# A change to a kernel

A Trainium2 kernel in raw Bass. Each change is traced through the code before it is run; then its result is given, and at the end why.

## The inputs

From the reference program:

~~~python
D_MODEL = 1024
BATCH = 1
SEQ = 1024
DEPTH = 1
DEC_BATCH = 8
DEC_SEQ = 1
PAST_LEN = 2048
PAGE_SIZE = 128
HEAD_DIM = 64
GLA_HEADS = 4
GLA_LOWRANK = 16
GLA_TAU = 16.0
GLA_CHUNK = 64
NSA_HEADS = 8
NSA_KV_HEADS = 2
NSA_GROUP = NSA_HEADS // NSA_KV_HEADS
CMP_BLOCK = 32
CMP_STRIDE = 16
CMP_HIDDEN = 64
SEL_BLOCK = 64
SEL_RATIO = SEL_BLOCK // CMP_STRIDE
SEL_TOPK = 16
WINDOW = 512
NSA_QBLOCK = 128
FORCE_SCORE = 1.0e4
MLSTM_HEADS = 4
MLSTM_CHUNK = 64
CONV_WIDTH = 4
D_FF = 4 * D_MODEL
EPS = 1e-6
GLA_W = GLA_HEADS * HEAD_DIM
NSA_W = NSA_HEADS * HEAD_DIM
KV_W = NSA_KV_HEADS * HEAD_DIM
MLSTM_W = MLSTM_HEADS * HEAD_DIM
MIX_W = GLA_W + NSA_W + MLSTM_W
IN_SPLITS = (GLA_W, GLA_W, GLA_W, GLA_W, GLA_LOWRANK,
             NSA_W, KV_W, KV_W, KV_W, KV_W, KV_W, KV_W, 3 * NSA_HEADS,
             MLSTM_W, MLSTM_W, MLSTM_HEADS, MLSTM_HEADS, MLSTM_W)
IN_W = sum(IN_SPLITS)
kernel_name = 'hybrid_gla_nsa_mlstm_step'
~~~

The reference program's inputs, by name, type and shape:

~~~text
x_prompt: float32 [1, 1024, 1024]
x_sample: float32 [8, 1, 1024]
cache_nsa_kv: float32 [1, 160, 128, 4, 2, 64]
cache_nsa_win: float32 [1, 8, 512, 2, 2, 64]
state_gla: float32 [1, 8, 4, 64, 64]
state_mlstm_c: float32 [1, 8, 4, 64, 64]
state_mlstm_n: float32 [1, 8, 4, 64]
state_mlstm_m: float32 [1, 8, 4]
state_mlstm_conv: float32 [1, 8, 3, 256]
page_table: int32 [8, 16]
norm1_g: float32 [1, 1024]
w_in: float32 [1, 1024, 3120]
gla_a_w: float32 [1, 16, 256]
gla_a_b: float32 [1, 256]
gla_norm_g: float32 [1, 64]
nsa_qk_g: float32 [1, 4, 64]
nsa_gate_b: float32 [1, 24]
cmp_pe: float32 [1, 2, 32, 64]
cmp_w1: float32 [1, 2, 32, 64, 64]
cmp_b1: float32 [1, 2, 64]
cmp_w2: float32 [1, 2, 64, 64]
cmp_b2: float32 [1, 2, 64]
ml_conv_w: float32 [1, 4, 256]
ml_conv_b: float32 [1, 256]
ml_wq: float32 [1, 4, 64, 64]
ml_wk: float32 [1, 4, 64, 64]
ml_gate_b: float32 [1, 2, 4]
ml_norm_g: float32 [1, 64]
ml_skip: float32 [1, 256]
w_out: float32 [1, 1024, 1024]
norm2_g: float32 [1, 1024]
w_up: float32 [1, 1024, 4096]
w_down: float32 [1, 4096, 1024]
~~~

## The kernel

This version passes the check below. Parts that the changes do not touch are left out, as marked.

~~~python
import math
import concourse.bass as bass
from concourse import mybir
from contextlib import ExitStack
F32 = mybir.dt.float32
F32R = mybir.dt.float32r
U32 = mybir.dt.uint32
I32 = mybir.dt.int32
ACT = mybir.ActivationFunctionType
ALU = mybir.AluOpType
AX = mybir.AxisListType
ds = bass.ds
P = 128
D = 1024
T = 1024
NS = 8
TT = T + NS
NT = 3
TC = TT // NT
KD = D // P
TQ = T // P
# ... lines 22 to 28 left out
def semaphores(nc, ctx, stage, also=()):
    held = list(also)
    def give_back():
        nc.clear_and_free_semaphores(held)
        nc.all_engine_barrier()
    ctx.callback(give_back)
    def sem(name):
        held.append(nc.alloc_semaphore(f"{stage}_{name}"))
        return held[-1]
    return sem
# ... lines 39 to 43 left out
        last = nc.tensor.matmul(out, wL, mH, start=False, stop=stop and k == n - 1)
    return last
GQ, GK, GV, GR, GA = 0, 256, 512, 768, 1024
NQ, NG, MU, MV, MI, MF, MO = 1040, 2320, 2344, 2600, 2856, 2860, 2864
# ... lines 48 to 50 left out
NB = T // 16 - 1
# ... lines 52 to 54 left out
COLUMNS = (None, MU, MU + P, GQ, GQ + P, NQ + 4 * P, NQ + 5 * P, NQ + 7 * P, NQ + 9 * P, NQ + 6 * P, NQ + 8 * P,
# ... lines 56 to 58 left out
def project_and_prepare(nc, io, keep):
    x_p = io["x_prompt"].rearrange("b t d -> (b t) d")
    x_s = io["x_sample"].rearrange("b t d -> (b t) d")
    w_in = io["w_in"].rearrange("l d n -> (l d) n").rearrange("(k p) n -> p k n", p=P)
    xTd = io["xT"].rearrange("(k p) t -> p k t", p=P)
    zT, zS = io["zT"], io["zS"]
# ... lines 65 to 71 left out
    whole = lambda s: seq(s, 2) + 1
    ring = lambda s: 0 if s == 0 else (s - 2) % 4
    cols = [slice(third * TC, (third + 1) * TC) for third in range(NT)]
    with ExitStack() as ctx:
        sb = lambda n, s, d=F32: ctx.enter_context(nc.sbuf_tensor(n, s, d))
        sem = semaphores(nc, ctx, "project")
# ... lines 78 to 81 left out
        zb = sb("zb", [P, 4, TT])
# ... lines 83 to 92 left out
        A, B, C, V, E = (hold[:, at:at + n] for at, n in ((HOLD_A, 6912), (HOLD_B, 2080), (HOLD_C, 2048), (HOLD_D, 4096), (HOLD_E, 4128)))
# ... lines 94 to 107 left out
        w1 = V[:, :].rearrange("p (s a r b e) -> p s a r b e", s=2, a=2, r=8, b=2)
        qk_at = [V[:, n * T:(n + 1) * T] for n in (0, 2, 0, 1)] + [qt[:, n, 0:T] for n in range(2)]
        Z = [ctx.enter_context(nc.psum_tensor(f"pz{i}", [P, 512], F32)) for i in range(3)]
        L = [ctx.enter_context(nc.psum_tensor(f"pl{i}", [P, 512], F32)) for i in range(3)]
# ... lines 112 to 118 left out
        z_done, z_copied, z_stored, gates_stored = sem("z_done"), sem("z_copied"), [sem(f"z_stored{i}") for i in range(4)], sem("gates_stored")
# ... lines 120 to 131 left out
        q_stored = [sem(f"q_stored{n}") for n in range(6)]
        w1_stored, qk_high, qk_low = sem("w1_stored"), sem("qk_high"), sem("qk_low")
        qk_low_at = lambda n: V[:, (2 * n + 1) * T:(2 * n + 2) * T] if n < 2 else zb[:, ring(n + 9), 0:T]
        RAW0 = 16 * len(GATES)
        SMALL = 16 * 14
        with nc.Block() as block:
# ... lines 138 to 166 left out
            def _(sp):
                def load_weights(s):
                    sp.wait_ge(wL_ready, s)
                    sp.dma_start(raw[:, :, :], w_in[:, :, COLUMNS[s]:COLUMNS[s] + P]).then_inc(raw_in, 16)
                def store_x(t):
                    n = P if t < TQ else NS
                    sp.wait_ge(xt_copied, 2 * t + 2)
# ... lines 174 to 185 stand in the diff
                sp.wait_ge(set_ready, 1)
                for at, n, to in GATES:
                    sp.dma_start(raw[:, :, to:to + n], w_in[:, :, at:at + n]).then_inc(raw_in, 16)
                for t in range(3, TQ + 1):
                    n, src = (P, x_p[t * P:(t + 1) * P, :]) if t < TQ else (NS, x_s[:, :])
                    sp.wait_ge(xt_done, t - 2)
                    sp.wait_ge(ss_ready, t - 2)
                    sp.dma_start(xin[0:n, t % 3, :], src).then_inc(x_in[t % 3], 16)
# ... lines 194 to 269 left out
                for s in range(19, 25):
# ... lines 271 to 276 left out
                    if s == 22:
                        sp.wait_ge(n_copied, 35)
                        sp.dma_start(zS[:, GV:GV + 256], zsb[:, 0:256]).then_inc(zs_stored, 16)
# ... lines 280 to 288 stand in the diff
                pe.wait_ge(const_ready, 3)
# ... lines 290 to 305 left out
                def product(s, third):
# ... lines 307 to 313 left out
                    split_product(nc, Z[n % 3][:, 0:TC], [(winH[:, s % 2, k, :], winL[:, s % 2, k, :]) for k in range(KD)],
                                  [(hH[:, k, cols[third]], hL[:, k, cols[third]]) for k in range(KD)]).then_inc(z_done, 1)
# ... lines 316 to 517 left out
            def _(act):
# ... lines 519 to 543 left out
                def high_weights(s):
                    act.wait_ge(raw_in, RAW0 + 16 * s)
                    if s >= 2:
                        act.wait_ge(z_done, whole(s - 2))
# ... lines 548 to 554 stand in the diff
                    for third in range(NT):
                        act.wait_ge(la_done, hp * NT + third + 1)
                        nc.scalar.activation(t1[:, cols[third]], L[third][:, 0:TC], ACT.Abs, bias=ab[:, hp:hp + 1]).then_inc(ls_abs, 1)
# ... lines 558 to 564 left out
                def first_out(b, dst, col):
                    nc.scalar.activation(dst[:, 0:4, col:col + P], taken(b)[:, :].rearrange("p (i d) -> p i d", i=4), ACT.Copy).then_inc(n_copied, 1)
                def rest_out(b, dst, col, decoded):
# ... lines 568 to 574 left out
                def mlstm_out(idx):
                    for third in range(NT):
                        act.wait_ge(mqk_done, idx * NT + third + 1)
                        nc.scalar.activation(mqk[:, idx, cols[third]], L[third][:, 0:TC], ACT.Copy,
                                             scale=1.0 if idx < 2 else HD ** -0.5).then_inc(mqk_copied, 1)
# ... lines 580 to 584 left out
                def square(n, s):
# ... lines 586 to 588 left out
                    nc.scalar.activation(qt[:, n % 2, :], zb[:, ring(s), :], ACT.Square).then_inc(sq_ready, 1)
                def high_qk(n):
                    act.wait_ge(qn_ready, n + 1)
# ... lines 592 to 598 stand in the diff
                        act.wait_ge(ssq_done, 3 * n + third + 1)
                        nc.scalar.activation(qt[:, n % 2, cols[third]], L[third][:, 0:TC], ACT.Sqrt,
# ... lines 601 to 616 left out
                act.dma_start(zT[MI:MI + 4, :], zb[64:68, 0, :]).then_inc(gates_stored, 16)
                act.dma_start(zT[MF:MF + 4, :], zb[96:100, 0, :]).then_inc(gates_stored, 16)
                high_weights(3)
                act.wait_ge(small_in, SMALL)
                nc.scalar.activation(ngs, zb[32:56, 0, :], ACT.Sigmoid, bias=ngb[:, :]).then_inc(gates_ready, 1)
# ... lines 622 to 670 left out
                kv = L[2][0:64, 0:2 * NB].rearrange("p (h n) -> p h n", h=2)
# ... lines 672 to 717 left out
                high_weights(17)
# ... lines 719 to 725 stand in the diff
                    high_weights(s)
                    if n == 0:
# ... lines 728 to 734 stand in the diff
                    high_weights(s)
# ... lines 736 to 740 left out
            def _(dve):
# ... lines 742 to 749 left out
                def gained(t):
# ... lines 751 to 754 left out
                    nc.vector.tensor_tensor(hc[:, t % 2, :, 0:n], xTr[t % 7][:, :, 0:n],
                                            g1[:, :].unsqueeze(2).broadcast_to([P, KD, n]), ALU.mult).then_inc(hc_ready, 1)
# ... lines 757 to 766 left out
                def scale_z(s, third):
# ... lines 768 to 771 left out
                    dst = um[:, s - 1, 3 + third * TC:3 + (third + 1) * TC] if s in (1, 2) else zb[:, ring(s), cols[third]]
# ... lines 773 to 960 left out
                normal(1, 10, 2)
# ... lines 962 to 973 stand in the diff
                    scale_z(s, 1)
                    normal(s - 11, s - 2, 1)
                    scale_z(s, 2)
                    low_weights(s + 2)
# ... lines 978 to 984 stand in the diff
                        dve.wait_ge(z_stored[ring(s)], 32)
# ... lines 986 to 992 left out
FULL, WIN, CMP = 1, 2, 0
FIRST_TILE = lambda i, branch: 0 if branch == FULL else max(0, i - 4)
TILES = lambda i, branch: i + 1 if branch == FULL else min(i + 1, 5)
HEAD_TILES = TQ + 5
TILE_ORDER = [(i, kv) for i in range(TQ) for kv in range(2)]
# ... lines 998 to 1004 stand in the diff
        self.units, self.tile_units, self.tile_at = [], [0], []
        self.steps, self.step_at, self.bank, self.freed = [], [0], [], []
        self.groups, self.tile_end = [], []
        self.step_of, self.pm_at = {}, {}
        last_user = [-1] * 4
        ring = 0
        for t, (i, kv) in enumerate(TILE_ORDER):
            for heads in ((0, 1), (2, 3)):
                u = len(self.units)
                self.units.append((i, kv, heads))
                self.tile_at.append(t)
                steps = [(u, CMP, (0, 1, 2, 3))] if heads[0] == 0 else []
# ... lines 1017 to 1019 left out
                for step in steps:
# ... lines 1021 to 1030 left out
                    ring = (ring + wide) % 4
# ... lines 1032 to 1039 left out
        at = 0
# ... lines 1041 to 1046 left out
        wanted, after = [0] * len(self.steps), float(len(self.groups))
# ... lines 1048 to 1052 left out
        for s, (u, branch, heads) in enumerate(self.steps):
# ... lines 1054 to 1074 left out
    def scores_of_block(self, i):
        last = max(t for t, tile in enumerate(TILE_ORDER) if tile[0] == i)
        return self.step_at[self.tile_units[last + 1]]
# ... lines 1078 to 1082 left out
NPAGE = 16
DEC_LOADS = 6 + 4 * NS + NPAGE
def load_decode(sp, io, at, loaded):
    q2, ksn, kwn, v_new, gates, gbias, pages = (at[k] for k in ("q2", "ksn", "kwn", "v_new", "gates", "gbias", "pages"))
    for p in range(NPAGE):
        sp.dma_start(pages[p * 8:p * 8 + 8, :], io["page_table"][:, p:p + 1].rearrange("s a -> a s").broadcast_to([8, NS])).then_inc(loaded, 16)
    for h in range(2):
        rows = slice(h * 64, h * 64 + 64)
        sp.dma_start(q2[rows, :, :], io["qkT"][h * 256:h * 256 + 256, :].rearrange("(g d) s -> d g s", d=64)).then_inc(loaded, 16)
# ... lines 1092 to 1100 left out
def attend_prompt(nc, io, keep, at_dec):
    ident, nat, gnat, kcmp, vcmp, oT = (keep[k] for k in ("ident", "rows_nat", "gates_nat", "kcmpT", "vcmp", "nsaT"))
    sched = Schedule()
# ... lines 1104 to 1120 stand in the diff
        cden, crs = sb("cden", [P, 4, 4]), sb("crs", [P, 2, 4])
        S = ctx.enter_context(nc.psum_tensor("pS", [P, 4 * 512], F32))
        PT = [ctx.enter_context(nc.psum_tensor(f"pT{i}", [P, 512], F32)) for i in range(2)]
# ... lines 1124 to 1130 stand in the diff
            sem("s_done"), sem("nm_ready"), sem("p_ready"), sem("scaled"), sem("rs_ready"), sem("win_scaled"), sem("pt_done"), sem("copied_a"), sem("copied_v"),
            sem("pv_done"), sem("o_used"))
        upper, lower = slice(0, 64), slice(64, P)
        halves = (upper, lower)
        def weights_of(u, h, branch):
            at = sched.pm_at[u, h, branch]
            w = 1 if branch == CMP else TILES(sched.units[u][0], branch)
            part, at = (pm[0], at) if at < PM_SPLIT else (pm[1], at - PM_SPLIT)
            return part[:, at * P:(at + w) * P]
        with nc.Block() as block:
            @block.gpsimd
            def _(pool):
                nc.gpsimd.memset(masks_at[:, :, :], 0.0).then_inc(masks, 1)
                nc.gpsimd.iota(off[:, :], pattern=[[0, 1]], base=0, channel_multiplier=1).then_inc(off_ready, 1)
# ... lines 1145 to 1153 left out
                def scale_sliding(s):
                    u, branch, heads = sched.steps[s]
                    i, kv, own = sched.units[u]
                    pool.wait_ge(rs_ready, sched.win_at[s])
                    for h in heads:
                        gate = (kv * 4 + h) * 3 + WIN
# ... lines 1160 to 1166 stand in the diff
            def _(sp):
                def load_q(n):
# ... lines 1169 to 1183 stand in the diff
                for n in range(NQS, len(KEY_PARTS) - 1):
                    load_keys(n)
                for n in range(NQS, TQ):
                    load_q(n)
                load_decode(sp, io, at_dec, dec_in)
                sp.wait_ge(dec_in, 16 * DEC_LOADS)
            @block.tensor
            def _(pe):
                pe.wait_ge(masks_r, 1)
                pe.wait_ge(c_split, 1)
                def score(s):
                    u, branch, heads = sched.steps[s]
                    i, kv, _ = sched.units[u]
                    bank = S[:, sched.bank[s] * 512:]
# ... lines 1198 to 1207 stand in the diff
                        nc.tensor.matmul(bank[:, 0:4 * P], ident_r[:, :], cmask_r[:, i, :].unsqueeze(1).broadcast_to([P, 4, P]),
                                         start=True, stop=False)
                        for h in range(4):
                            q = qb[:, kv * 4 + h, :]
                            nc.tensor.matmul(bank[:, h * P:(h + 1) * P], q, cHL[:, kv, :], start=False, stop=False)
                            last = nc.tensor.matmul(bank[:, h * P:(h + 1) * P], q, cLH[:, kv, :], start=False, stop=h == 3)
                        last.then_inc(s_done, 1)
                        return
                    nk, k0 = TILES(i, branch), FIRST_TILE(i, branch)
                    keys = kv if branch == FULL else kv + 2
                    if i == 0:
                        nc.tensor.matmul(bank[:, 0:len(heads) * P], ident_r[:, :], diag_r[:, :].unsqueeze(1).broadcast_to([P, len(heads), P]),
# ... lines 1220 to 1227 stand in the diff
                        q = qb[:, kv * 4 + h, :]
                        mine = bank[:, at_head * nk * P:]
                        for b in range(0, nk, 4):
# ... lines 1231 to 1239 stand in the diff
                    last.then_inc(s_done, 1)
                def turn(n):
# ... lines 1242 to 1249 left out
                    for k, (h, branch, c) in enumerate(tiles):
                        last = nc.tensor.transpose(bank[:, k * P:(k + 1) * P], weights_of(u, h, branch)[:, c * P:(c + 1) * P], ident[:, :])
                    last.then_inc(pt_done, 1)
                def weigh(n):
                    u, kind, tiles = sched.groups[n]
                    i, kv, heads = sched.units[u]
                    t = sched.tile_at[u]
                    pe.wait_ge(copied_a if n % 2 == 0 else copied_v, n // 2 + 1)
                    bank, src = O[t % 2], ptT[n % 4]
# ... lines 1259 to 1264 left out
                    else:
                        end = n == sched.tile_end[t]
                        cols = slice(heads[0] // 2 * P, (heads[0] // 2 + 1) * P)
# ... lines 1268 to 1288 left out
            def _(act):
# ... lines 1290 to 1297 left out
                def exponentials(s):
                    u, branch, heads = sched.steps[s]
                    i, kv, own = sched.units[u]
# ... lines 1301 to 1316 left out
                def copy_out(t):
                    i, kv = TILE_ORDER[t]
                    act.wait_ge(pv_done, sched.tile_end[t] + 1)
# ... lines 1320 to 1327 stand in the diff
                    if n - 4 == sched.tile_end[out]:
# ... lines 1329 to 1333 left out
            def _(dve):
                for at in (0, 64):
                    last = nc.vector.tensor_copy(craw[at:at + 64, :, :], kcmp[:, :, :])
                last.then_inc(c_in, 1)
                dve.wait_ge(c_high, 1)
                nc.vector.tensor_tensor(cHL[lower, :, :], craw[lower, :, :], cHL[lower, :, :].bitcast(F32), ALU.subtract)
                nc.vector.tensor_tensor(cLH[upper, :, :], craw[upper, :, :], cLH[upper, :, :].bitcast(F32), ALU.subtract).then_inc(c_split, 1)
                def row_max(s):
                    u, branch, heads = sched.steps[s]
                    i, kv, _ = sched.units[u]
                    dve.wait_ge(s_done, s + 1)
# ... lines 1345 to 1353 left out
                def scale_head(s):
                    u, branch, heads = sched.steps[s]
                    i, kv, own = sched.units[u]
# ... lines 1357 to 1369 left out
                    mine = slice(heads[0] - own[0], heads[-1] - own[0] + 1)
                    nc.vector.reciprocal(rs[:, u % 8, mine, :], den[:, u % 8, mine, :]).then_inc(rs_ready, 1)
                    nc.vector.drain()
                    for h in heads:
                        gate = (kv * 4 + h) * 3 + FULL
# ... lines 1375 to 1377 left out
                def copy_turned(n):
                    dve.wait_ge(pt_done, n + 1)
                    if n >= 4:
# ... lines 1381 to 1401 stand in the diff
NBD = NG16 - 1
# ... lines 1403 to 1405 left out
def gla_and_gather(nc, io, keep, at):
    ident, vnat, decay, onat = (keep[k] for k in ("ident", "v_nat", "decay", "onat"))
    q2, gbias, qbd, q64, gates, rows_of, of_rows, idx, hid, G = (
        at[k] for k in ("q2", "gbias", "qbd", "q64", "gates", "rows_of", "of_rows", "idx", "hid", "G"))
    sS = io["sS"].rearrange("r (a f u p) -> r a f u p", a=2, f=2, u=4)
    zT = io["zT"]
# ... lines 1412 to 1431 stand in the diff
        TP, HIDP, og, kt = ps[0:2], ps[2:4], ps[4], ps[5]
# ... lines 1433 to 1440 left out
        first_level = lambda c: 6 if c < NCH - 1 else 4
# ... lines 1442 to 1450 stand in the diff
        sc_kept, sc_stored = sem("sc_kept"), [sem(f"sc_stored{i}") for i in range(2)]
# ... lines 1452 to 1455 left out
        with nc.Block() as block:
            @block.sync
            def _(sp):
                def load_z(c):
                    sp.dma_start(zq[:, c % 2, :, :], zT[GQ:GQ + 4 * P, c * P:(c + 1) * P].rearrange("(j p) t -> p j t", p=P)
                                 ).then_inc(z_in[c % 2], 16)
                def load_w1(half):
                    at = slice(half * 8, half * 8 + 8)
                    for j in range(2):
                        sp.dma_start(w1[:, j, at, :, :],
                                     io["w1S"].rearrange("p (j r w e) -> p j r w e", j=2, r=16, w=2)[:, j, at, :, :]).then_inc(w_in[half], 16)
# ... lines 1467 to 1469 left out
                sp.wait_ge(gathered[0], 16)
                load_w1(1)
                for s in range(NS):
# ... lines 1473 to 1475 left out
                    for half in range(2):
                        sp.wait_ge(gathered[half], 16 * (s + 1))
                        sp.dma_start(io["vS"][s, :, half * 8:half * 8 + 8, :].rearrange("p r (h d) -> p r h d", h=2),
                                     kv[half][:, :, 3, :, :]).then_inc(v_stored[half], 16)
# ... lines 1480 to 1491 left out
            def _(pool):
                def gather(s, half):
# ... lines 1494 to 1500 stand in the diff
                    pool.wait_ge(factors, c + 1)
                    pool.wait_ge(z_in[c % 2], 16 * (c // 2 + 1))
                    if c >= 2:
# ... lines 1504 to 1512 stand in the diff
                nc.gpsimd.memset(pT[:, :, :, :], 0.0)
                nc.gpsimd.memset(lvl[:, :, :].bitcast(I32), 1).then_inc(zeroed, 1)
                keys(0)
                pool.wait_ge(zeroed, 1)
# ... lines 1517 to 1520 left out
                nc.gpsimd.affine_select(out=lvl[:, 7, :].bitcast(I32), in_=lvl[:, 7, :].bitcast(I32), compare_op=ALU.is_equal, fill=0,
                                        base=0, pattern=[[1, P]], channel_multiplier=-1)
                for l in range(NL):
                    half = 1 << l
                    v = lvl[:, l, :].bitcast(I32).rearrange("p (b h c) -> p b h c", h=2, c=half)
# ... lines 1526 to 1700 left out
            def _(dve):
                def differences(c, levels):
                    b = decay[:, :, c * P:(c + 1) * P]
                    for l in levels:
                        if l < NL:
                            half = 1 << l
                            nb = P // (2 * half)
                            blocks = b.rearrange("p k (b w) -> p k b w", w=2 * half)
# ... lines 1709 to 1751 left out
                def add_hidden(s):
# ... lines 1753 to 1755 left out
                        last = nc.vector.tensor_tensor(own, HID[h][64:P, :, 1:P], own, ALU.add)
# ... lines 1757 to 1769 stand in the diff
                            copy_fill(it, n)
# ... lines 1771 to 1804 left out
def load_small_steps(sp, io, at, loads):
    zT = io["zT"]
# ... lines 1807 to 1817 left out
def load_steps(sp, io, at, mo_in, loads):
    zT, zS = io["zT"], io["zS"]
# ... lines 1820 to 1857 left out
        last = nc.gpsimd.tensor_copy(b2k[rws, :], b2[:, 0:1])
# ... lines 1859 to 1866 left out
def mlstm_prompt(nc, io, keep, at):
    ident, vnat, mqk, mknat, R, RN, hs = (keep[k] for k in ("ident", "v_nat", "mqk", "mk_nat", "rows", "rows_cols", "hs"))
    with ExitStack() as ctx:
        sb = lambda n, s, d=F32: ctx.enter_context(nc.sbuf_tensor(n, s, d))
        sem = semaphores(nc, ctx, "mlstm")
# ... lines 1872 to 1878 left out
        C = at["C"]
# ... lines 1880 to 1889 left out
        with nc.Block() as block:
            @block.sync
            def _(sp):
                load_steps(sp, io, at, mo_in, step_in)
                for h in range(4):
                    rws, cols = slice((h % 2) * 64, (h % 2) * 64 + 64), slice((h % 2) * 64, (h % 2) * 64 + 64)
# ... lines 1896 to 2027 left out
        at[n] for n in ("win", "qp", "own8", "pick64", "oN", "q64", "kwn", "v_new", "gates", "rows_of", "of_rows"))
    with ExitStack() as ctx:
        sb = lambda n, s, d=F32: ctx.enter_context(nc.sbuf_tensor(n, s, d))
        sem = semaphores(nc, ctx, "step")
        kv = sb("kvd", [P, HP, NS, 65])
        lf, wc, wl, em = (sb(n, [P, HP, NS]) for n in ("lf", "wcd", "wld", "emd"))
        mt, C, stored = at["mt"], at["C"], at["sample_out"]
        qbd, qbm = sb("qbd", [P, HP, NS, 2]), sb("qbm", [P, HP, NS, 2])
# ... lines 2036 to 2038 left out
        S = sb("Sw", [NR, WIN_ROWS])
# ... lines 2040 to 2050 left out
        zeroed, kt_done, copied_v, copied_a, sc_done, new_done, mx_ready, p_ready, pt_done, pt_copied, av_done, reduced, nat_done = (
            sem(n) for n in ("d_zeroed", "kt_done", "copied_v", "copied_a", "wsc_done", "new_done", "mx_ready", "wp_ready", "wpt_done",
                             "wpt_copied", "av_done", "reduced", "nat_done"))
# ... lines 2054 to 2057 left out
        heads = lambda bank, n: bank[0:64, n * 32:n * 32 + 32].rearrange("p (a k s) -> p a k s", a=2, k=2)
# ... lines 2059 to 2292 left out
def decode_tail(nc, io, keep, at):
# ... lines 2294 to 2296 left out
        at[k] for k in ("q64", "gates", "rows_of", "of_rows", "ksn", "v_new", "hid"))
    with ExitStack() as ctx:
        sb = lambda n, s, d=F32: ctx.enter_context(nc.sbuf_tensor(n, s, d))
        prompt_out, sample_out, first_in, gains_in = (at[n] for n in ("prompt_out", "sample_out", "first_in", "gains_in"))
        sem = semaphores(nc, ctx, "blocks", (prompt_out, sample_out, first_in, gains_in))
# ... lines 2302 to 2305 left out
        scratch = at["win"][:, :, :, :].rearrange("p s c x -> p (s c x)")
# ... lines 2307 to 2312 left out
        S = scratch[0:NR, 6 * NS * P:6 * NS * P + L]
# ... lines 2314 to 2327 left out
        MA, MB, VC0, VC1, CB, SR0, SR1, SM = (ctx.enter_context(nc.psum_tensor(f"pb{i}", [P, 512], F32)) for i in range(8))
# ... lines 2329 to 2583 left out
def mix_and_mixer(nc, io, keep, hH, hL):
    ident, eps, ones, uact, onat, nsaT, hs, mixS, pool_flat = (
        keep[k] for k in ("ident", "eps", "ones", "uact", "onat", "nsaT", "hs", "mixS", "onat_flat"))
# ... lines 2587 to 2591 left out
    cols = [slice(third * TC, (third + 1) * TC) for third in range(NT)]
    with ExitStack() as ctx:
        sb = lambda n, s, d=F32: ctx.enter_context(nc.sbuf_tensor(n, s, d))
        sem = semaphores(nc, ctx, "mixer")
# ... lines 2596 to 2612 left out
        with nc.sbuf_tensor("gates_mix", [P, 2, HP, TT], F32) as gates_mix:
# ... lines 2614 to 2633 left out
        stored = [sem(f"y_stored{i}") for i in range(4)]
        LAST = NFG - 1
        OUT = [(third, at, min(P, TC - at)) for third in range(NT) for at in range(0, TC, P)]
        with nc.Block() as block:
# ... lines 2638 to 2890 left out
            def _(dve):
# ... lines 2892 to 3030 left out
                def put_out(i):
                    n = OUT[i][2]
                    dve.wait_ge(out_t, i + 1)
                    if i >= 4:
                        dve.wait_ge(stored[i % 4], 16 * (i // 4))
# ... lines 3036 to 3049 left out
def program(nc, io):
    scratch = lambda n, s: nc.dram_tensor(f"{n}_scratch", s, F32, kind="Internal").ap()
    io["zT"] = scratch("zT", [IN_W, TT])
# ... lines 3053 to 3059 stand in the diff
    io["w1S"] = scratch("w1S", [P, 4096])
    io["sS"] = scratch("sS", [NR, L])
    with ExitStack() as ctx:
        sb = lambda n, s, d=F32: ctx.enter_context(nc.sbuf_tensor(n, s, d))
        keep = {"ident": sb("ident", [P, P]), "eps": sb("eps", [P, 1]), "ones": sb("ones", [P, P])}
# ... lines 3065 to 3070 left out
        with ExitStack() as inner:
            sbi = lambda n, s, d=F32: inner.enter_context(nc.sbuf_tensor(n, s, d, side="right"))
            hold = sbi("hold", [P, HOLD])
            keep.update({
# ... lines 3075 to 3078 left out
                "mqk": hold[:, HOLD_E:HOLD].rearrange("p (j t) -> p j t", j=4), "hold": hold,
                "gates_nat": sbi("gates_nat", [P, 9, 24]),
# ... lines 3081 to 3086 stand in the diff
            keep["onat"] = keep["onat_flat"][:, 0:TQ * 512].rearrange("p (i d) -> p i d", i=TQ)
            keep["nsaT"] = keep["onat_flat"][:, TQ * 512:TQ * D].rearrange("p (k t) -> p k t", k=4)
# ... lines 3089 to 3095 stand in the diff
                "qbd": sbi("qbd_n", [P, NS, 32]), "q64": sbi("q64", [64, NR]), "rows_of": sbi("rows_of", [NR, 16]),
                "of_rows": sbi("of_rows", [16, NR]),
                "hid": keep["onat"][:, :, 256:512].rearrange("p s (j n) -> p j s n", j=2),
                "G": sbi("Gst", [P, HP, P]), **place_small_steps(sbi),
                "prompt_out": nc.alloc_semaphore("prompt_states_out"), "sample_out": nc.alloc_semaphore("sample_states_out"),
                "first_in": nc.alloc_semaphore("first_weights_in"), "gains_in": nc.alloc_semaphore("gains_in"),
            })
            gla_and_gather(nc, io, keep, at)
            at.update(place_steps(sbi, keep))
            at["own4"] = sbi("own4", [P, 4, 8])
# ... lines 3106 to 3117 left out
    arrays, io = {}, {}
# ... lines 3119 to 3121 left out
        io[name] = nc.dram_tensor(f"in_{name}_dram", a.shape, _mybir.dt.from_np(a.dtype), kind="ExternalInput").ap()
# ... lines 3123 to 3129 left out
~~~

## The check

Each version is built for the chip and then run in the instruction-level simulator with its race detector on. The run must end, and the outputs must be finite and agree with the reference within bounds. A version can fail by a data race, a semaphore race, a deadlock, NaN or inf, wrong values, a read of memory that it has not written, or a refusal by the build. The simulator fills memory that was never written with NaN and refuses most reads of bytes that still belong to an earlier tile.

## Change 1, to the kernel above

~~~diff
--- before.py
+++ after.py
@@ -174,12 +174,15 @@
                     sp.dma_start(xTd[:, :, t * P:t * P + n], xTr[t % 7][:, :, 0:n]).then_inc(xt_stored[min(t, 2)], 16)
                 def store_qk(n, s):
                     rows = slice(QK_ROWS[n] * P, QK_ROWS[n] * P + P)
+                    dst = io["kB"] if n < 2 else io["qB"]
+                    first = 2 * (n if n < 2 else n - 2)
                     sp.wait_ge(qn_ready, n + 1)
                     sp.dma_start(io["qkT"][rows, :], zb[:, ring(s), T:TT]).then_inc(q_stored[n], 16)
-                    sp.wait_ge(qk_high, n + 1)
-                    sp.dma_start(io["qkH"][rows, :], qk_at[n]).then_inc(q_stored[n], 16)
-                    sp.wait_ge(qk_low, n + 1)
-                    sp.dma_start(io["qkL"][rows, :], qk_low_at(n)).then_inc(q_stored[n], 16)
+                    for half, ready, src in ((0, qk_high, qk_at[n]), (1, qk_low, qk_low_at(n))):
+                        sp.wait_ge(ready, n + 1)
+                        for h in range(2):
+                            sp.dma_start(dst[:, half, :, first + h, :].rearrange("i d t -> d i t"),
+                                         src[h * 64:h * 64 + 64, :].rearrange("d (i t) -> d i t", t=P)).then_inc(q_stored[n], 16)
                 sp.dma_start(g1[:, :], io["norm1_g"].rearrange("l (k p) -> p (l k)", p=P)).then_inc(g_in, 16)
                 for t in range(3):
                     sp.dma_start(xin[:, t, :], x_p[t * P:(t + 1) * P, :]).then_inc(x_in[t], 16)
@@ -280,9 +283,9 @@
                         sp.dma_start(zS[:, MV:MV + 256], zsb[:, 256:512]).then_inc(zs_stored, 16)
                 sp.wait_ge(out_done, 16 * (3 + 1 + 2 + 4 + NS))
                 for n in range(6):
-                    sp.wait_ge(q_stored[n], 48)
+                    sp.wait_ge(q_stored[n], 80)
                 sp.wait_ge(zs_stored, 16 * 4)
-                for i, stores in enumerate((1, 3, 3, 1)):
+                for i, stores in ((1, 2), (2, 2), (3, 1)):
                     sp.wait_ge(z_stored[i], 16 * stores)
             @block.tensor
             def _(pe):
@@ -548,7 +551,8 @@
                     nc.scalar.activation(winH[:, s % 2, :, :], raw[:, :, :], ACT.Copy).then_inc(wH_ready, 1)
                 def store_z(s):
                     act.wait_ge(z_copied, whole(s))
-                    act.dma_start(zT[COLUMNS[s]:COLUMNS[s] + P, :], zb[:, ring(s), :]).then_inc(z_stored[ring(s)], 16)
+                    stored = z_stored[ring(s)] if s < 22 else keep["late_z"]
+                    act.dma_start(zT[COLUMNS[s]:COLUMNS[s] + P, :], zb[:, ring(s), :]).then_inc(stored, 16)
                 def log_decay(hp):
                     if hp:
                         act.wait_ge(scanned, hp)
@@ -592,7 +596,7 @@
                     if n == 0:
                         act.wait_ge(w1_stored, 16)
                     elif n in (2, 3):
-                        act.wait_ge(q_stored[0], 48)
+                        act.wait_ge(q_stored[0], 80)
                     nc.scalar.activation(qk_at[n].bitcast(F32R), zb[:, ring(n + 9), 0:T], ACT.Copy).then_inc(qk_high, 1)
                 def roots(n):
                     for third in range(NT):
@@ -719,7 +723,7 @@
                 high_qk(4)
                 act.wait_ge(zs_stored, 32)
                 for n in (1, 2, 3):
-                    act.wait_ge(q_stored[n], 48)
+                    act.wait_ge(q_stored[n], 80)
                 for n, s in enumerate((18, 19, 20, 21)):
                     first_out(23 + 3 * n, vnat, n * P)
                     rest_out(23 + 3 * n, vnat, n * P, zsb[:, n * P:(n + 1) * P])
@@ -728,7 +732,7 @@
                         high_qk(5)
                 store_z(19)
                 for n in (4, 5):
-                    act.wait_ge(q_stored[n], 48)
+                    act.wait_ge(q_stored[n], 80)
                 for n, s in enumerate((22, 23)):
                     first_out(35 + 2 * n, mknat, n * P)
                     rest_out(35 + 2 * n, mknat, n * P, None)
@@ -962,12 +966,12 @@
                 for s in range(13, 17):
                     if s == 13:
                         dve.wait_ge(n_copied, 20)
-                        dve.wait_ge(q_stored[0], 48)
+                        dve.wait_ge(q_stored[0], 80)
                     elif s == 14:
                         dve.wait_ge(n_copied, 23)
-                        dve.wait_ge(q_stored[1], 48)
+                        dve.wait_ge(q_stored[1], 80)
                     else:
-                        dve.wait_ge(q_stored[s - 13], 48)
+                        dve.wait_ge(q_stored[s - 13], 80)
                     scale_z(s, 0)
                     low_qk(s - 12)
                     normal(s - 11, s - 2, 0)
@@ -978,7 +982,7 @@
                     normal(s - 11, s - 2, 2)
                 for s in range(17, NSLOT):
                     if s < 19:
-                        dve.wait_ge(q_stored[s - 13], 48)
+                        dve.wait_ge(q_stored[s - 13], 80)
                     elif s < 23:
                         dve.wait_ge(n_copied, 26 + 3 * (s - 19))
                     else:
@@ -998,7 +1002,7 @@
 BLOCK_ORDER = list(dict.fromkeys(i for i, kv in TILE_ORDER))
 KEY_PARTS = (0, 1, 2, 4, 6, 8)
 NQS = 4
-PM_TILES, PM_SPLIT = 64, 32
+PM_TILES, PM_SPLIT = 56, 32
 LEAD, RATE, SCALE_LAG = 3, 1.5, 1
 class Schedule:
     def __init__(self):
@@ -1104,17 +1108,22 @@
     NU, NG_ALL = len(sched.units), len(sched.groups)
     with ExitStack() as ctx:
         sb = lambda n, s, d=F32: ctx.enter_context(nc.sbuf_tensor(n, s, d))
-        sem = semaphores(nc, ctx, "attend")
-        kHL, kLH = sb("kHL", [P, 4, T], F32R), sb("kLH", [P, 4, T], F32R)
+        sem = semaphores(nc, ctx, "attend", (keep["late_z"],))
+        kHL, kLH = sb("kHL", [P, TQ, 4, P], F32R), sb("kLH", [P, TQ, 4, P], F32R)
+        at_dec["pages_at"] = nc.sbuf_base
+        with ExitStack() as ahead:
+            pages_ahead = at_dec["pages_ahead"] = ahead.enter_context(nc.sbuf_tensor("pages_ahead", [P, 8 * 512], F32))
+        sb("ahead_rest", [P, 8 * P])
+        qS = [sb(f"qS{n}", [P, 8, P], F32R) for n in range(NQS)]
         free = keep["onat"][:, :, :].rearrange("p i d -> p (i d)")
-        cHL, cLH, craw = sb("cHL", [P, 2, P], F32R), sb("cLH", [P, 2, P], F32R), sb("craw", [P, 2, P])
+        pm = (free[:, 0:PM_SPLIT * P], sb("pm", [P, (PM_TILES - PM_SPLIT) * P]))
+        cHL, cLH = sb("cHL", [P, 2, P], F32R), sb("cLH", [P, 2, P], F32R)
         diag_r, edge_r, ident_r, cmask_r = (sb("diag_r", [P, P], F32R), sb("edge_r", [P, P], F32R), sb("ident_r", [P, P], F32R),
                                             sb("cmask_r", [P, TQ, P], F32R))
-        pm = (free[:, 0:PM_SPLIT * P], sb("pm", [P, (PM_TILES - PM_SPLIT) * P]))
         free2 = keep["hs"][:, :, :, :].rearrange("p i h e -> p (i h e)")
         ptT = [free2[:, n * 4 * P:(n + 1) * 4 * P] for n in range(4)]
-        qS = [sb(f"qS{n}", [P, 8, P], F32R) for n in range(NQS)]
-        masks_at = pm[1][:, 0:10 * P].rearrange("p (i c) -> p i c", c=P)
+        craw = sb("craw", [P, 2, P])
+        masks_at = pm[0][:, (PM_SPLIT - 10) * P:PM_SPLIT * P].rearrange("p (i c) -> p i c", c=P)
         diag, edge, cmask = masks_at[:, 0, :], masks_at[:, 1, :], masks_at[:, 2:10, :]
         nm, mx = sb("nm", [P, 4, 4]), sb("mx", [P, 4])
         den, rs = sb("den", [P, 8, 2, 2]), sb("rs", [P, 8, 2, 2])
@@ -1124,7 +1133,8 @@
         O = [ctx.enter_context(nc.psum_tensor(f"pO{i}", [P, 512], F32)) for i in range(2)]
         q_in = [sem(f"q_in{n}") for n in range(NQS)]
         k_in = [sem(f"k_in{n}") for n in range(len(KEY_PARTS) - 1)]
-        dec_in, off_ready = sem("dec_in"), sem("off_ready")
+        dec_in, off_ready, idx_ready = sem("dec_in"), sem("off_ready"), sem("idx_ready")
+        cache = io["cache_nsa_kv"].rearrange("l n (g r) k h d -> (l n g) (r k h d)", r=8)
         pages, off, idx = (at_dec[k] for k in ("pages", "off", "idx"))
         c_in, c_high, c_split, masks, masks_r = sem("c_in"), sem("c_high"), sem("c_split"), sem("masks"), sem("masks_r")
         s_done, nm_ready, p_ready, scaled, rs_ready, win_scaled, pt_done, copied_a, copied_v, pv_done, o_used = (
@@ -1160,7 +1170,16 @@
                         last = nc.gpsimd.tensor_scalar(weights_of(u, h, WIN), weights_of(u, h, WIN), rs[:, u % 8, h - own[0], 1:2],
                                                        gnat[:, i, gate:gate + 1], ALU.mult, ALU.mult)
                     last.then_inc(win_scaled, 1)
+                def gather_ahead():
+                    pool.wait_ge(idx_ready, 1)
+                    pool.wait_ge(s_done, sched.scores_of_block(BLOCK_ORDER[-2]))
+                    nc.gpsimd.indirect_dma_start(out=pages_ahead[:, :], out_offset=None, in_=cache,
+                                                 in_offset=bass.IndirectOffsetOnAxis(ap=idx[:, 0, 0:1].bitcast(U32), axis=0)
+                                                 ).then_inc(at_dec["gathered0"], 16)
+                ahead_at = [s for s in range(len(sched.steps)) if sched.steps[s][1] == WIN and sched.units[sched.steps[s][0]][0] == BLOCK_ORDER[-1]][3]
                 for s in range(len(sched.steps)):
+                    if s == ahead_at:
+                        gather_ahead()
                     if sched.steps[s][1] == WIN:
                         scale_sliding(s)
             @block.sync
@@ -1169,15 +1188,13 @@
                     i = BLOCK_ORDER[n]
                     if n >= NQS:
                         sp.wait_ge(s_done, sched.scores_of_block(BLOCK_ORDER[n - NQS]))
-                    for half, part in zip(halves, ("qkH", "qkL")):
-                        sp.dma_start(qS[n % NQS][half, :, :].bitcast(F32),
-                                     io[part][0:4 * P, i * P:(i + 1) * P].rearrange("(h d) t -> d h t", d=64)).then_inc(q_in[n % NQS], 16)
+                    sp.dma_start(qS[n % NQS][:, :, :].bitcast(F32), io["qB"][i].rearrange("p d h t -> (p d) h t")).then_inc(q_in[n % NQS], 16)
                 def load_keys(n):
-                    cols = slice(KEY_PARTS[n] * P, KEY_PARTS[n + 1] * P)
-                    for tile, parts in ((kHL, ("qkH", "qkL")), (kLH, ("qkL", "qkH"))):
-                        for half, part in zip(halves, parts):
-                            sp.dma_start(tile[half, :, cols].bitcast(F32),
-                                         io[part][4 * P:6 * P, cols].rearrange("(n d) t -> d n t", d=64)).then_inc(k_in[n], 16)
+                    blocks = slice(KEY_PARTS[n], KEY_PARTS[n + 1])
+                    sp.dma_start(kHL[:, blocks, :, :].bitcast(F32), io["kB"][blocks].rearrange("i p d n t -> (p d) i n t")).then_inc(k_in[n], 16)
+                    for half in range(2):
+                        sp.dma_start(kLH[halves[half], blocks, :, :].bitcast(F32),
+                                     io["kB"][blocks, 1 - half].rearrange("i d n t -> d i n t")).then_inc(k_in[n], 16)
                 for n in range(NQS):
                     load_q(n)
                     load_keys(n)
@@ -1198,10 +1215,10 @@
                     n_q = BLOCK_ORDER.index(i)
                     qb = qS[n_q % NQS]
                     if s == sched.step_at[u] and sched.first_of_tile(u):
-                        pe.wait_ge(q_in[n_q % NQS], 32 * (n_q // NQS + 1))
+                        pe.wait_ge(q_in[n_q % NQS], 16 * (n_q // NQS + 1))
                         for n in range(len(KEY_PARTS) - 1):
                             if KEY_PARTS[n] <= i:
-                                pe.wait_ge(k_in[n], 64)
+                                pe.wait_ge(k_in[n], 48)
                     if sched.freed[s]:
                         pe.wait_ge(p_ready, sched.freed[s])
                     if branch == CMP:
@@ -1220,8 +1237,8 @@
                                          start=True, stop=False)
                         for n, h in enumerate(heads):
                             q, out = qb[:, kv * 4 + h, :], bank[:, n * P:(n + 1) * P]
-                            nc.tensor.matmul(out, q, kHL[:, keys, 0:P], start=False, stop=False)
-                            last = nc.tensor.matmul(out, q, kLH[:, keys, 0:P], start=False, stop=h == heads[-1])
+                            nc.tensor.matmul(out, q, kHL[:, 0, keys, :], start=False, stop=False)
+                            last = nc.tensor.matmul(out, q, kLH[:, 0, keys, :], start=False, stop=h == heads[-1])
                         last.then_inc(s_done, 1)
                         return
                     for at_head, h in enumerate(heads):
@@ -1231,9 +1248,9 @@
                             m = min(4, nk - b)
                             cut = [(c, mask) for c, mask in ((nk - 1, diag_r), (0 if branch == WIN and i >= 4 else -1, edge_r))
                                    if b <= c < b + m]
-                            out, at = mine[:, b * P:(b + m) * P], slice((k0 + b) * P, (k0 + b + m) * P)
-                            nc.tensor.matmul(out, q, kHL[:, keys, at], start=True, stop=False)
-                            last = nc.tensor.matmul(out, q, kLH[:, keys, at], start=False, stop=not cut)
+                            out, at = mine[:, b * P:(b + m) * P], slice(k0 + b, k0 + b + m)
+                            nc.tensor.matmul(out, q, kHL[:, at, keys, :], start=True, stop=False)
+                            last = nc.tensor.matmul(out, q, kLH[:, at, keys, :], start=False, stop=not cut)
                             for n, (c, mask) in enumerate(cut):
                                 last = nc.tensor.matmul(mine[:, c * P:(c + 1) * P], ident_r[:, :], mask[:, :],
                                                         start=False, stop=n == len(cut) - 1)
@@ -1320,8 +1337,11 @@
                     nc.scalar.activation(oT[:, kv * 2:kv * 2 + 2, i * P:(i + 1) * P],
                                          O[t % 2][:, 0:2 * P].rearrange("p (j t) -> p j t", j=2), ACT.Copy).then_inc(o_used, 1)
                 out = 0
+                first_own = min(s for s in range(len(sched.steps)) if sched.pm_at[sched.steps[s][0], sched.steps[s][2][-1], sched.steps[s][1]] >= PM_SPLIT)
                 for n in range(NG_ALL):
                     for s in sched.placed[n]:
+                        if s == first_own:
+                            act.wait_ge(keep["late_z"], 16 * 3)
                         exponentials(s)
                     if n % 2 == 0:
                         copy_turned(n)
@@ -1381,21 +1401,24 @@
                         dve.wait_ge(pv_done, n - 3)
                     w = len(sched.groups[n][2]) * P
                     nc.vector.tensor_copy(ptT[n % 4][:, 0:w], PT[n % 2][:, 0:w]).then_inc(copied_v, 1)
+                def gather_rows():
+                    dve.wait_ge(off_ready, 1)
+                    dve.wait_ge(dec_in, 16 * DEC_LOADS)
+                    nc.vector.tensor_scalar(off[:, :], off[:, :], 7, 1, ALU.bitwise_and, ALU.logical_shift_left)
+                    nc.vector.tensor_scalar(pages[:, :], pages[:, :], 4, None, ALU.logical_shift_left)
+                    nc.vector.drain()
+                    nc.vector.tensor_tensor(idx[:, 0, :], pages[:, :], off[:, :].broadcast_to([P, NS]), ALU.bitwise_or)
+                    nc.vector.drain()
+                    nc.vector.tensor_scalar(idx[:, 1, :], idx[:, 0, :], 1, None, ALU.bitwise_or).then_inc(idx_ready, 1)
                 for n in range(NG_ALL):
+                    if n == sched.tile_end[-3] + 1:
+                        gather_rows()
                     for s in sched.placed[n]:
                         row_max(s)
                     for s in sched.scaling[n]:
                         scale_head(s)
                     if n % 2:
                         copy_turned(n)
-                dve.wait_ge(off_ready, 1)
-                dve.wait_ge(dec_in, 16 * DEC_LOADS)
-                nc.vector.tensor_scalar(off[:, :], off[:, :], 7, 1, ALU.bitwise_and, ALU.logical_shift_left)
-                nc.vector.tensor_scalar(pages[:, :], pages[:, :], 4, None, ALU.logical_shift_left)
-                nc.vector.drain()
-                nc.vector.tensor_tensor(idx[:, 0, :], pages[:, :], off[:, :].broadcast_to([P, NS]), ALU.bitwise_or)
-                nc.vector.drain()
-                nc.vector.tensor_scalar(idx[:, 1, :], idx[:, 0, :], 1, None, ALU.bitwise_or)
 NR = 8 * NS
 L = 2048
 NG16 = L // 16
@@ -1412,20 +1435,24 @@
     cache = io["cache_nsa_kv"].rearrange("l n (g r) k h d -> (l n g) (r k h d)", r=8)
     with ExitStack() as ctx:
         sb = lambda n, s, d=F32: ctx.enter_context(nc.sbuf_tensor(n, s, d))
-        sem = semaphores(nc, ctx, "gla")
+        sem = semaphores(nc, ctx, "gla", (at["gathered0"],))
         spare = keep["rows_nat"][:, :, :].rearrange("p i c -> p (i c)")
         dd = [spare[:, n * HP * 9 * P:(n + 1) * HP * 9 * P].rearrange("p (k l t) -> p k l t", k=HP, l=9) for n in range(2)]
         kd = [spare[:, 2 * HP * 9 * P:2 * HP * 9 * P + HP * 8 * P].rearrange("p (k l t) -> p k l t", k=HP, l=8), sb("kd1", [P, HP, 8, P])]
         zq = sb("zq", [P, 2, 4, P])
+        lvl = sb("lvl", [P, 8, P], U32)
+        w1 = sb("w1_heads", [P, 2, 16, 2, 64])
+        if at["pages_at"] > nc.sbuf_base:
+            sb("pages_pad", [P, (at["pages_at"] - nc.sbuf_base) // 4])
+        sb("pages_kept", [P, 8 * 512])
+        second = sb("page_rows1", [P, 8 * 512])
         eb = sb("eb", [P, 2, HP])
-        lvl = sb("lvl", [P, 8, P], U32)
         pT = sb("pTg", [P, 2, HP, P])
         kn = sb("kn", [P, HP, P])
         carry, warm = sb("carry", [1, 1]), sb("warm_exp", [1, 1])
         sst = sb("sst", [P, 2, 2 * P])
-        rows = sb("page_rows", [P, 2, 8 * 512])
-        kv = [rows[:, half, :].rearrange("p (r k h d) -> p r k h d", r=8, k=4, h=2) for half in range(2)]
-        w1 = sb("w1_heads", [P, 2, 16, 2, 64])
+        rows = [at["pages_ahead"], second]
+        kv = [rows[half][:, :].rearrange("p (r k h d) -> p r k h d", r=8, k=4, h=2) for half in range(2)]
         tr = keep["hs"][:, :, :, :].rearrange("p i h e -> p (i h e)")[:, 0:4 * 512].rearrange("p (a b) -> p a b", a=4)
         sc = ctx.enter_context(nc.psum_tensor("prs", [P, 1024], F32))
         ps = [ctx.enter_context(nc.psum_tensor(f"pr{i}", [P, 512], F32)) for i in range(6)]
@@ -1442,9 +1469,10 @@
         def copies(s, n):
             own = by_act if n in by_act else by_dve
             return len(own) * s + own.index(n) + 1
+        q_zeroed = sem("q_zeroed")
         zeroed, gated, q_laid, setup, masked, small_in = sem("zeroed"), sem("gated"), sem("q_laid"), sem("setup"), sem("masked"), sem("small_in")
         z_in, w_in, gathered, v_stored = (
-            [sem(f"z_in{i}") for i in range(2)], [sem(f"w_in{i}") for i in range(2)], [sem(f"gathered{i}") for i in range(2)],
+            [sem(f"z_in{i}") for i in range(2)], [sem(f"w_in{i}") for i in range(2)], [at["gathered0"], sem("gathered1")],
             [sem(f"v_stored{i}") for i in range(2)])
         f_done, copied_a, copied_v, f_used, hid_copied, hid_ready = (
             sem("f_done"), sem("copied_a"), sem("copied_v"), sem("f_used"), sem("hid_copied"), sem("hid_ready"))
@@ -1494,7 +1522,7 @@
                     if s:
                         pool.wait_ge(f_done, NFILL * (s - 1) + 6 * half + 6)
                         pool.wait_ge(v_stored[half], 16 * s)
-                    nc.gpsimd.indirect_dma_start(out=rows[:, half, :], out_offset=None, in_=cache,
+                    nc.gpsimd.indirect_dma_start(out=rows[half][:, :], out_offset=None, in_=cache,
                                                  in_offset=bass.IndirectOffsetOnAxis(ap=idx[:, half, s:s + 1].bitcast(U32), axis=0)
                                                  ).then_inc(gathered[half], 16)
                 def keys(c):
@@ -1504,9 +1532,8 @@
                         pool.wait_ge(og_done, c - 1)
                     nc.gpsimd.tensor_tensor(kd[c % 2][:, :, :, :], zq[:, c % 2, 2:4, :].unsqueeze(2).broadcast_to([P, HP, 8, P]),
                                             dd[c % 2][:, :, 0:8, :], ALU.mult).then_inc(keyed, 1)
-                gather(0, 0)
+                nc.gpsimd.memset(qbd[:, :, :], 0.0).then_inc(q_zeroed, 1)
                 gather(0, 1)
-                nc.gpsimd.memset(qbd[:, :, :], 0.0)
                 nc.gpsimd.memset(rows_of[:, :], 1.0)
                 nc.gpsimd.memset(of_rows[:, :], 1.0)
                 nc.gpsimd.memset(G[:, :, :], 0.0)
@@ -1757,13 +1784,14 @@
                     last.then_inc(hid_ready, 1)
                 nc.vector.tensor_tensor(gates[:, :], gates[:, :], gbias[:, :], ALU.add).then_inc(gated, 1)
                 differences(0, range(9)).then_inc(diffs, 1)
-                dve.wait_ge(zeroed, 1)
+                dve.wait_ge(q_zeroed, 1)
                 for h in range(2):
                     rws = slice(h * 64, h * 64 + 64)
                     last = nc.vector.tensor_copy(qbd[rws, :, h * 4:h * 4 + 4], q2[rws, :, :].rearrange("p g s -> p s g"))
                     nc.vector.tensor_copy(q64[:, :].rearrange("p (s h g) -> p s h g", h=2, g=4)[:, :, h, :],
                                           q2[rws, :, :].rearrange("p g s -> p s g"))
                 last.then_inc(q_laid, 1)
+                dve.wait_ge(zeroed, 1)
                 for it in range(NCH):
                     for n in range(NFILL):
                         if n in by_dve:
@@ -3053,7 +3081,7 @@
     io["zS"] = scratch("zS", [NS, IN_W])
     io["xT"] = scratch("xT", [D, TT])
     io["qkT"] = scratch("qkT", [6 * P, NS])
-    io["qkH"], io["qkL"] = scratch("qkH", [6 * P, T]), scratch("qkL", [6 * P, T])
+    io["qB"], io["kB"] = scratch("qB", [TQ, 2, 64, 8, P]), scratch("kB", [TQ, 2, 64, 4, P])
     io["vS"] = scratch("vS", [NS, P, 16, P])
     io["moS"] = scratch("moS", [P, HP * TT])
     io["grS"] = scratch("grS", [P, HP * TT])
@@ -3081,6 +3109,7 @@
                 "kcmpT": sbi("kcmpT", [64, 2, P]), "vcmp": sbi("vcmp", [P, 2, 64]),
                 "rows": sbi("rows", [P, T]),
             })
+            keep["late_z"] = nc.alloc_semaphore("late_z_stored")
             project_and_prepare(nc, io, keep)
             keep["hs"] = sb("hs", [P, NCH, 4, 65])
             keep["onat_flat"] = sb("onat", [P, KD * TT])
@@ -3089,7 +3118,7 @@
             at = {
                 "q2": sbi("q2", [P, 4, NS]), "ksn": sbi("ksn", [64, NS, 2]), "kwn": sbi("kwn", [64, NS, 2]),
                 "v_new": sbi("v_new", [16, 2, 64]), "gates": sbi("gates_dec", [NR, 3]), "gbias": sbi("gbias2", [NR, 3]),
-                "pages": sbi("pages", [P, NS], I32), "off": sbi("off", [P, 1], I32), "idx": sbi("idx", [P, 2, NS], I32),
+                "gathered0": nc.alloc_semaphore("first_pages"), "pages": sbi("pages", [P, NS], I32), "off": sbi("off", [P, 1], I32), "idx": sbi("idx", [P, 2, NS], I32),
             }
             attend_prompt(nc, io, keep, at)
             at.update({
~~~

### Trace

1. The hunks in diff order:
- `store_qk`: the stores to `qkH`/`qkL` become per-head stores into `kB`/`qB`; `q_stored[n]` rises by five increments.
- Waits on `q_stored` go from 48 to 80; the SP tail drops `z_stored[0]` and lowers the others.
- `store_z` for slots from 22 signals `keep["late_z"]`.
- `PM_TILES` 64 to 56. Attend tensors are reordered; `pages_ahead`, `ahead_rest` and a moved `masks_at` appear.
- `gather_ahead` is added on Pool, with `idx_ready` and `gathered0`.
- Query and key loads and matmul key slices follow the new layout; `q_in` waits 16, `k_in` 48.
- ACT waits on `late_z` before `first_own`. `gather_rows` moves into the DVE loop.
- GLA tensors are reordered, `rows` is split, `q_zeroed` is added.
- `program` changes scratch tensors and allocates the semaphores.

2. Counts of `q_stored`. There is one store of the sample columns plus two halves times two heads, so 5 × 16 = 80. All changed waits say 80. The SP tail waits for all six, so every `kB`/`qB` byte lands before attend. Closed.

3. Layout. Do the new tensors hold the same values? `COLUMNS[9]` and `[10]` are `NQ+6P` and `NQ+8P`, selected and window keys, hence n = 0 and 1 with head slots 0..1 and 2..3. `keys = kv` or `kv + 2` matches. `kHL` merges `(p d)`, high then low; `kLH[halves[half]]` takes `1 - half`, low then high. `qB[i]` merges high over low. One plus two DMAs give `k_in` 48, one gives `q_in` 16. The three-dimensional moving operand against a flat output has m × 128 ≤ 512 columns, within a bank. These hold.

4. `late_z` count. `ring(s) = (s - 2) % 4`, so slots 22, 23, 24 use rings 0, 1, 2. The old totals (1, 3, 3, 1) less those give (0, 2, 2, 1), as the new tail has. The DVE wait `z_stored[ring(s)] >= 32` for reuse of rings 1 and 2 still has the two earlier stores. `late_z` reaches 48, ACT waits for 48, and attend clears it afterwards. The count closes.

5. What do those three stores still read when project ends? They read `zb[:, 0:3, :]`, contiguous in a partition: 3 × 1032 × 4 = 12384 bytes. Nothing printed at project's tail waits for them now, and the barrier does not fence these ACT DMAs: the Trainium skill's DMA page says the ordering an author has is the completion semaphore.

6. Which attend tensors can stand over those bytes? From the common left base: `hs` 8 × 260 × 4 = 8320; `onat` 33024, to 41344; `kHL`, `kLH` 32768, to 74112; `ahead_rest` 4096, to 78208; four `qS` of 4096, to 94592; `pm[1]` 24 × 512 = 12288, to 106880; then `cHL`, `cLH` to 108928, the mask copies, `cmask_r`, `craw` to 115584. The ACT wait stands before the first use of `pm[1]` only, and `masks_at` has left `pm[1]`, so `pm[1]` is meant to cover the live part of `zb`.

7. Is it large enough? 12384 is 96 bytes more than 12288. Any placement of `zb` that meets `pm[1]` therefore also touches `qS[3]` below it or `cHL` above it, or lies over both. The lines that place `zb` (78 to 81) are left out, so its exact base cannot be fixed.

8. Are the neighbours guarded? `load_q(3)` runs in `for n in range(NQS)` with no wait for n < 4. `cHL` is needed before the first score: PE waits `c_split`, DVE waits `c_high`. The first exponential comes after scores, so the `late_z` wait is later than both. A write of either neighbour over `zb` has nothing printed ordering it after the store's read.

9. Could `zb` lie elsewhere without conflict? `kHL`, `kLH`, the first `qS`, and the mask copies are written at once. `ahead_rest` is only 4096 bytes. `nsaT` with its 256 spare bytes could contain it, 16640 against 16512, and `copy_out(0)` comes behind ACT's `late_z` wait. Above 115584 there is little room: `hold` alone takes 19264 × 4 = 77056 on the right of about 212992, and project has further tensors. No other harmless home is visible, though hidden lines prevent proof.

10. `pages_ahead`. It covers `ahead_rest` and `qS[0..2]`: 4096 + 12288 = 16384. Block 7 uses `qS[3]`, and Pool waits for the scores of block 6, last user of `qS[2]`. So the gather overwrites no live query. In GLA, `kd1` 8192 + `zq` 4096 + `lvl` 4096 + `w1` 16384 = 32768, equal to `kHL` + `kLH`, so `pages_kept` falls exactly on it without a pad, and consumers wait `gathered[0]`.

11. Does the gather lock up? Pool holds at a WIN step of block 7 for `idx_ready`. DVE computes that at `tile_end[-3] + 1`, before tile 14's groups, after needing groups only through tile 13. SP's decode loads wait at most for block 3's scores. `off_ready` is signalled early on Pool. No cycle appears. The page indices pass two drains and then `idx_ready`.

12. `masks_at` in `pm[0]`, tiles 22 to 31: PE waits `masks_r` before any score and exponentials follow scores, so the conversion precedes reuse. `q_zeroed` follows the memset of `qbd`; the later DVE wait on `zeroed` precedes `copy_fill`. `gathered0` starts at 16 in place of `gather(0, 0)`, so counts by s agree.

13. Weighing. Layout, counts and the gather hold. The weak place is the deferred `zb` stores: live bytes exceed the guarded tile by 96, and neighbours on both sides are written without waiting for `late_z`. The likely first failure is a detected race between a late `zT` store's read of `zb` and an early attend write, into `cHL` or `qS[3]`. The hidden base of `zb` leaves real doubt.

Verdict before the run: it fails with a data race (chance of passing: 46 in 100).

### Result

The version failed with a data race.

~~~text
RaceCondition: Single-core race (core 0)
WRITE(qS3) without proper synchronization with prior op READ(zb) that updates late_z_stored to 16, but this WRITE only waited on late_z_stored >= 0. Both are SDMA packets (numbered per (queue, engine) ring, over the whole run, in the order their producers registered them): prior is packets on HWDGE queue of Activation (qActDynamicHW) engines 0,1,2,3,4,5,6,7,8,9,10,11,12,13,14,15 (#7 on engine 0); current is packets on HWDGE queue of SP (qSPDynamicHW) engines 0,1,2,3,4,5,6,7,8,9,10,11,12,13,14,15 (#153 on engine 0): different DMA queues, and nothing but a waited semaphore orders packets across  [cut]
Prior Instruction I-3266 : ACT DMACopy wait:S[project_z_copied]>=69 out=[dt.float32@zT_scratch_set+924672:[[1032, 128], [1, 1032]]] in=[dt.float32@zb_set:[[4128, 128], [1, 1032]]] queue=qActDynamicHW mode=Copy oob_is_err=True cce_op=AluOpType.bypass single_packet=False ant_dge_precooked=True  update:S[late_z_stored]+=16
Current Instruction I-3960 :  SP DMACopy out=[dt.float32@qS3_set:[[1024, 128], [1, 1024]]] in=[dt.float32@qB_scratch_set+393216:[[1024, 128], [1, 1024]]] queue=qSPDynamicHW mode=Copy oob_is_err=True cce_op=AluOpType.bypass single_packet=False ant_dge_precooked=True  update:S[attend_q_in3]+=16
~~~

## Trying a fix

Step 8 found this fault. The message's WRITE(qS3), the SP load that raises `attend_q_in3`, waits on `late_z_stored` >= 0 only, while the ACT store that raises it by 16 still reads `zb`. Step 8's `cHL` has the same unguarded start; the message's end is cut.

~~~diff
--- before.py
+++ after.py
@@ -1197,4 +1197,6 @@
                                      io["kB"][blocks, 1 - half].rearrange("i d n t -> d i n t")).then_inc(k_in[n], 16)
                 for n in range(NQS):
+                    if n == NQS - 1:
+                        sp.wait_ge(keep["late_z"], 16 * 3)
                     load_q(n)
                     load_keys(n)
@@ -1353,4 +1355,5 @@
             @block.vector
             def _(dve):
+                dve.wait_ge(keep["late_z"], 16 * 3)
                 for at in (0, 64):
                     last = nc.vector.tensor_copy(craw[at:at + 64, :, :], kcmp[:, :, :])
~~~

All three late stores are issued before attend, so 48 is reached without attend and no wait can lock. The SP wait orders the `qS3` load after their reads; the DVE wait holds back `c_in`, and with it likely the writes of `cHL`. No tile moves. The risk is a fault hidden behind this one: another tile over `zb` at a place the left-out lines decide, or a fault in the page gather across the stage end. Those risks are moderate. Chance of passing: 77 in 100.

The patched version passed the check.

The pass confirms the SP wait: `load_q(3)` now follows all three late stores (the patched version was not run on a chip). It cures the fault but adds more order than the message asks for. `load_keys(3)` and `load_keys(4)` queue behind the wait, and DVE's `craw` copies wait too. The DVE hunk guesses at left-out lines, the base of `zb` and ACT's start, and no run tested it alone. With `load_q(3)` and its wait placed behind the key loads, those loads would not be held.

## Why change 1 failed

The rule that decides the case is in the message, "nothing but a waited semaphore orders packets across" queues. The Trainium skill's page "DMA: Bandwidth & Descriptors" agrees: the ordering that a kernel author has is the completion semaphore. Before the change SP's tail in project waited for every `z_stored` count, (1, 3, 3, 1) stores, so no attend write could meet a store's read. A chip is exposed too: should the load land first, `zT` would take query bytes in place of z (not run).

The trace in hindsight. The forecast before the first run was right. Step 8 decided it, and step 7 supplied the size argument, 12384 against 12288, which recounts correctly.

One detail is false. Step 1 says the SP tail drops `z_stored[0]` "and lowers the others"; only `z_stored[1]` and `z_stored[2]` are lowered, from 3 stores to 2, while `z_stored[3]` stays at 1, as step 4's (0, 2, 2, 1) has it.

Steps 6, 7 and 9 left the base of `zb` open. The failing run settles that `qS3` overlaps it. Steps 8 and 13 offered `cHL` as well. The printed part of the message does not name it, and the patched version holds back DVE's writes of it, and likely ACT's, so neither run shows whether it overlaps.

Steps 3, 10, 11 and 12, which closed the layout, gather and mask questions, agree with the patched version, which keeps those lines and passes.

To carry over. When a store's completion wait is moved past the end of a stage, list every later tensor placed over the source bytes, and check that every write to those bytes, DMA loads on other queues included, is ordered after a wait for the full count of the stores that read them.
